# A change to a kernel

A Trainium2 kernel in raw Bass. Each change is traced through the code before it is run; then its result is given, and at the end why.

## The inputs

From the reference program:

~~~python
D_MODEL = 1024
BATCH = 1
SEQ = 256
DEPTH = 2
N_GROUPS = 4
GROUP_W = D_MODEL // N_GROUPS
EPS = 1e-6
MLSTM_HEADS = 4
MLSTM_DH = GROUP_W // MLSTM_HEADS
MLSTM_CONV = 4
MLSTM_CHUNK = 64
MLA_HEADS = 4
MLA_NOPE = 64
MLA_ROPE = 32
MLA_V = GROUP_W // MLA_HEADS
MLA_Q_RANK = 192
MLA_KV_RANK = 128
ROPE_BASE = 10000.0
Q_BLOCK = 128
GLA_HEADS = 4
GLA_DK = GROUP_W // (2 * GLA_HEADS)
GLA_DV = GROUP_W // GLA_HEADS
GLA_GATE_RANK = 16
GLA_TAU = 16.0
GLA_CHUNK = 64
CONV_CH = GROUP_W
CONV_WIDTH = 31
D_FF = 256 * ((8 * D_MODEL // 3 + 255) // 256)
N_EXPERTS = 8
TOP_K = 2
MOE_BLOCK = 256
N_DENSE = (DEPTH + 1) // 2
N_MOE = DEPTH // 2
IN_SPLITS = (
    2 * MLSTM_HEADS * MLSTM_DH,
    MLSTM_HEADS * MLSTM_DH,
    MLSTM_HEADS * MLSTM_DH,
    2 * MLSTM_HEADS,
    MLA_Q_RANK,
    MLA_KV_RANK,
    MLA_ROPE,
    GLA_HEADS * GLA_DK,
    GLA_HEADS * GLA_DK,
    GLA_HEADS * GLA_DV,
    GLA_HEADS * GLA_DV,
    GLA_GATE_RANK,
    2 * CONV_CH,
)
~~~

The reference program's inputs, by name, type and shape:

~~~text
x: float32 [1, 256, 1024]
positions: int32 [1, 256]
norm1_g: float32 [2, 1024]
w_in: float32 [2, 1024, 2680]
mlstm_conv_w: float32 [2, 4, 512]
mlstm_conv_b: float32 [2, 512]
mlstm_gate_b: float32 [2, 8]
mla_q_norm_g: float32 [2, 192]
mla_w_uq: float32 [2, 192, 384]
mla_kv_norm_g: float32 [2, 128]
mla_w_ukv: float32 [2, 128, 512]
gla_w_alpha: float32 [2, 16, 128]
gla_b_alpha: float32 [2, 128]
conv_w: float32 [2, 31, 256]
conv_b: float32 [2, 256]
conv_ln_g: float32 [2, 256]
conv_ln_b: float32 [2, 256]
fuse_g: float32 [2, 1024]
w_out: float32 [2, 1024, 1024]
norm2_g: float32 [2, 1024]
ffn_w_gate: float32 [1, 1024, 2816]
ffn_w_up: float32 [1, 1024, 2816]
ffn_w_down: float32 [1, 2816, 1024]
moe_router: float32 [1, 1024, 8]
moe_w_gate: float32 [1, 8, 1024, 2816]
moe_w_up: float32 [1, 8, 1024, 2816]
moe_w_down: float32 [1, 8, 2816, 1024]
final_norm_g: float32 [1024]
~~~

## The kernel

This version passes the check below. Parts that the changes do not touch are left out, as marked.

~~~python
import math
from contextlib import ExitStack
import numpy as np
import concourse.bass as bass
from concourse import mybir
F32 = mybir.dt.float32
F32R = mybir.dt.float32r
I32 = mybir.dt.int32
U32 = mybir.dt.uint32
ALU = mybir.AluOpType
ACT = mybir.ActivationFunctionType
AX_X = mybir.AxisListType.X
LN_EXP = "natural_log_exp_and_others"
P = 128
# ... lines 15 to 33 left out
IN_AT = {name: p for p, name in enumerate(IN_ORDER)}
# ... lines 35 to 45 left out
WIDE = 512
CHUNKS = 6
LAST = CHUNKS - 1
N_FFN = 33
def ffn_pieces():
    order = []
    for c in range(CHUNKS):
# ... lines 53 to 57 left out
FFN_AT = {key: n for n, key in enumerate(FFN_ORDER)}
# ... lines 59 to 63 left out
FILL_OF = [SLOT_OF[:n + 1].count(v) for n, v in enumerate(SLOT_OF)]
BEFORE_OF = [max([m for m in range(n) if SLOT_OF[m] == v], default=None) for n, v in enumerate(SLOT_OF)]
# ... lines 66 to 71 stand in the diff
LANDED = 16
ROWS_AT = 4
# ... lines 74 to 80 stand in the diff
N_JOBS = 8
EARLY_LOADS = ("x0_in", "x1_in", "norm1_in")
# ... lines 83 to 88 left out
    at = RING_PLACE[v]
# ... lines 90 to 98 left out
    def done(self, ins):
        self.n += 1
        ins.then_inc(self.sem, 1)
    def wait(self, lag=0):
        if self.n > lag:
            self.eng.wait_ge(self.sem, self.n - lag)
def build(nc, x, positions, norm1_g, w_in, mlstm_conv_w, mlstm_conv_b, mlstm_gate_b,
# ... lines 106 to 109 left out
    DEPTH, D, _ = w_in.shape
    S = x.shape[1]
    TT = S // P
    KD = D // P
# ... lines 114 to 116 left out
    E = moe_w_gate.shape[1]
# ... lines 118 to 126 left out
    def sb(name, shape, dt=F32, where=ctx):
        return where.enter_context(nc.sbuf_tensor(name, shape, dt))
    with ctx:
        with ExitStack() as part:
            sb("ring_0_to_4", [P, 5, PIECE], F32, part)
            with ExitStack() as first:
# ... lines 133 to 160 left out
        ident = sb("ident", [P, P])
# ... lines 162 to 167 left out
        with ExitStack() as part:
# ... lines 169 to 178 left out
            twin_w = sb("twin_w", [P, E], F32, part)
            twin_t = sb("twin_t", [P, E], F32, part)
        ctx.enter_context(nc.sbuf_tensor("keep_mask", [P, 3, P], F32))
        before = sb("before", [P, P])
# ... lines 183 to 206 left out
        turn = sb("turn", [P, 2, TT, 16])
# ... lines 208 to 235 left out
        wslot = sb("wslot", [P, 1])
# ... lines 237 to 251 left out
        keep_un = ctx.enter_context(nc.sbuf_tensor("keep_un", [P, TT, D], F32))
        with ExitStack() as part:
            y = sb("y", [P, TT, D], F32, part)
# ... lines 255 to 276 left out
        with ExitStack() as part:
            sg = sb("sg", [P, TT, WIDE], F32, part)
# ... lines 279 to 282 left out
            zeros = sb("zeros", [P, D], F32, part)
        with ExitStack() as part:
            rank_slot = sb("rank_slot", [P, PIECE], F32, part)
            raw_slots = sb("raw_slots", [P, 2, PIECE], F32, part)
            with ExitStack() as norms:
                norm_sq = sb("norm_sq", [P, D], F32, norms)
            fin_g = sb("fin_g", [P, D], F32, part)
            size_f = 4 * (1024 + 1024 + 4096 + 1024 - 96)
        ctx.enter_context(nc.sbuf_tensor("keep_b", [P, max(size_b, size_f) // 4 + 96], F32))
        with ExitStack() as part:
            with ExitStack() as rows:
                yrows = sb("yrows", [P, D], F32, rows)
                xrows = sb("xrows", [P, D], F32, rows)
# ... lines 296 to 299 left out
        with ExitStack() as part:
            with ExitStack() as rows:
# ... lines 302 to 309 stand in the diff
            job_rank = sb("job_rank", [P, TT, E], F32, part)
            over = sb("over", [P, LEVELS, E], F32, part)
# ... lines 312 to 320 left out
            jobs_i = sb("jobs_i", [P, OVER + 1], I32, part)
            by_slot = sb("by_slot", [P, 3, E], F32, part)
# ... lines 323 to 330 stand in the diff
        low = sb("low", [P, SPLIT, PIECE], F32R)
        tokens_d = nc.dram_tensor("token_rows", [S, D], F32, kind="Internal").ap()
        tokens_q = tokens_d.rearrange("r (q d) -> (r q) d", q=4)
        xrows_q = xrows[:, :].rearrange("p (j d) -> p j d", j=4)
        ones_at = [part[:, 768:1024].rearrange("p (t n) -> p t n", t=TT) for part in (yrows, xrows)]
        SLOT_ROW = P
        slots_d = nc.dram_tensor("slot_rows", [P * E, SLOT_ROW], F32, kind="Internal").ap()
        ZEROED = 16
        SLOTTED = 288
        bank = [ctx.enter_context(nc.psum_tensor(f"bank{i}", [P, 512], F32)) for i in range(8)]
# ... lines 341 to 353 left out
        UP_FIRST, GATE_FIRST = (6, 3), (2, 5)
        START_BANKS = (((2, 0, 1, 4), (3, 5, 7, 6)), ((0, 1, 4, 7), (3, 4, 7, 0)))
# ... lines 356 to 361 stand in the diff
        xT = spare[:, :, P:2 * P]
        by_quad = xs.rearrange("p (b k) (q c) -> p q b k c", b=2, q=4)
        pairs = spare[:, 0:4, P:2 * P].rearrange("p (t k) c -> p t k c", t=TT)
        sems = {}
        for name in (
# ... lines 367 to 379 left out
                "conf_n", "conf_ln", "conf_sig", "y_c", "out_half",
                                "silu_ready", "hid_ready", "hid_tr", "hTh_ready",
# ... lines 382 to 384 left out
                "gath_ready", "selT_ready", "yh_ready", "yl_ready",
                "scat_ready", "added", "scaled_ready", "row_ready", "tokens_written", "places_ready", "ones_ready", "rows_added", "out_ready", "end_moved",
# ... lines 387 to 417 left out
        def jobs(eng, big, half, finish):
            for j in range(E - 1):
                (half if j in HALF_JOBS else big)(j)
# ... lines 421 to 431 left out
        def place_of(j, p):
            return (N_FFN * j + p) % DEEP if isinstance(j, int) else OVER_PLACES[p % RING]
        def landed_of(j, p):
            if isinstance(j, int):
                return landed_before(place_of(j, p), N_FFN * j + p + 1)
            v = place_of(j, p)
            return OVER_TOTAL * j + (landed_before(v, N_JOBS * N_FFN) - OVER_TOTAL * N_JOBS + LANDED * (p // RING + 1))
# ... lines 439 to 506 stand in the diff
            def load(n, dst_src):
                if BEFORE_OF[n] is not None:
# ... lines 509 to 532 left out
            def load_ffn(n0, l, wg, wu, wd):
                for i, (kind, c) in enumerate(FFN_ORDER):
# ... lines 535 to 537 left out
                    if kind[0] == "d":
                        dst = slot(n).rearrange("p (f n) -> p f n", f=2)
                        src = wd.rearrange("(f p) n -> p f n", p=P)
                        f0 = 4 * c + 2 * int(kind[1])
                        load(n, [(dst[:, f:f + 1, :], src[:, f0 + f:f0 + f + 1, :]) for f in (0, 1)])
                    elif c < LAST:
                        dst = slot(n).rearrange("p (k n) -> p k n", k=4)
                        src = (wu if kind[0] == "u" else wg).rearrange("(k p) n -> p k n", p=P)
                        k0 = 4 * int(kind[1])
                        load(n, [(dst[:, k:k + 2, :], src[:, k0 + k:k0 + k + 2, c * WIDE:(c + 1) * WIDE]) for k in (0, 2)])
                    else:
                        dst = slot(n).rearrange("p (k n) -> p k n", k=4)
                        k0 = 0 if kind == "a" else 4
                        load(n, [(dst[:, :, g * 256:(g + 1) * 256],
                                  w.rearrange("(k p) n -> p k n", p=P)[:, k0:k0 + 4, c * WIDE:c * WIDE + 256])
                                 for g, w in enumerate((wg, wu))])
# ... lines 554 to 566 left out
            def expert(e, j):
# ... lines 568 to 570 left out
                for p, (kind, i) in enumerate(MOE_ORDER):
# ... lines 572 to 587 left out
                    else:
                        sp.wait_ge(s["rstd_ready"], 8)
                        sp.dma_start(fin_g[:, :], bc(final_norm_g.rearrange("(a d) -> a d", a=1), [P, D])).then_inc(s["fin_in"], 16)
# ... lines 591 to 596 left out
                    if isinstance(j, int) and g == N_JOBS * N_FFN - 1:
                        sp.dma_start(dst[:, 0:D], src[:, 0:D]).then_inc(moe_loaded[place_of(j, p)], 16)
                        sp.dma_start(dst[:, D:2 * D], src[:, D:2 * D]).then_inc(s["end_moved"], 16)
# ... lines 600 to 616 left out
            sp.dma_start(out[0, P:2 * P, 512:D], h[:, 1, 512:D]).then_inc(s["end_moved"], 16)
            sp.wait_ge(s["end_moved"], 16 * 4)
        @block.gpsimd
        def _(pool):
# ... lines 621 to 647 left out
            rows = lambda i, n: stage[i:i + n, 0, :]
# ... lines 649 to 692 left out
            part_of = cossin
            for l in range(DEPTH):
                n0 = LAYER_PIECES[l]
                def split_low(name):
                    n = n0 + IN_AT[name]
                    width = in_width(name)
# ... lines 699 to 750 left out
                for i, op in ((0, ALU.subtract), (1, ALU.add)):
                    out_ = slice(64 + 16 * i, 80 + 16 * i)
# ... lines 753 to 788 left out
            for j in range(E):
                pool.memset(job_at[:, j:j + 1], float(JOB_AT[j]))
                last = pool.memset(job_cap[:, j:j + 1], 32.0 * chunks_of(j))
# ... lines 792 to 795 left out
            for half in range(2):
                at = slice(512 * half, 512 * half + 512)
# ... lines 798 to 801 left out
            for q in range(4):
                chain.done(pool.memset(quarter[32 * q:32 * q + 32, :], float(q)))
# ... lines 804 to 809 left out
            for k, w in enumerate((w1, w2)):
# ... lines 811 to 819 left out
            for r in range(3):
                for a in range(4):
                    at = 32 * r + 8 * a
                    pool.dma_start(table[at:at + 8, :, :], by_rank[r, a, :, :, 0:4]).then_inc(s["tokens_in"], 16)
            pool.wait_ge(s["tokens_in"], SLOTTED)
            chain.done(pool.tensor_scalar(by_slot[0:96, 0, :], table[0:96, :, 2], -4.0, float(4 * S), ALU.mult, ALU.add))
            chain.done(pool.tensor_scalar(by_slot[0:96, 1, :], table[0:96, :, 2], -1.0, float(S), ALU.mult, ALU.add))
# ... lines 827 to 842 stand in the diff
            chain.wait()
            pool.tensor_scalar(quad_idx[:, :, :], by_part[:, :, 0, :], quarter[:, 0:1], None, ALU.add).then_inc(s["places_ready"], 1)
            pool.wait_ge(s["places_ready"], 2)
            def gather_rows(n):
# ... lines 847 to 850 left out
                chain.done(pool.memset(xrows_q[:, 0:chunks_of(n), :], 0.0))
                chain.wait()
                for r in range(chunks_of(n)):
# ... lines 854 to 858 left out
        def _(act):
            chain = Chain(act, s["act_chain"])
            def split_high(n, width=PIECE):
# ... lines 862 to 864 left out
                act.activation(high[:, n % SPLIT, 0:width], slot(n)[:, 0:width], ACT.Copy).then_inc(s["high_ready"], 1)
            def tile_rstd(t, k=None, squares=un, halves=False):
                if halves:
                    for i in range(2):
                        act.wait_ge(s["h_ready"], 4 * k + 2 * t + i + 1)
                        at = slice(i * 512, (i + 1) * 512)
                        chain.done(act.activation(squares[:, t, at], h[:, t, at], ACT.Square, accum_out=ss[:, t, i:i + 1]))
                    chain.wait()
                    chain.done(act.activation(ss[:, t, 1:2], ss[:, t, 1:2], ACT.Copy, scale=1.0 / D, bias=EPS))
                    bias = ss[:, t, 1:2]
                else:
                    if k is not None:
                        act.wait_ge(s["h_ready"], 4 * k + 2 * t + 2)
                    chain.done(act.activation(squares[:, t, :] if squares is un else squares, h[:, t, :], ACT.Square, accum_out=ss[:, t, 0:1]))
                    bias = epst[:, :]
                chain.wait()
                chain.done(act.activation(lnv[:, t, 0:1], ss[:, t, 0:1], ACT.Ln, bias=bias, scale=1.0 / D))
# ... lines 882 to 887 left out
            def tile_gains(k, first, t, banks, steps=range(4)):
                for g in steps:
                    act.wait_ge(s["norm_tr"], steps_before(k) + 4 * t + g + 1)
                    for i in range(2):
                        kd = 2 * g + i
                        last = act.activation(uTh[:, kd, t * P:(t + 1) * P], bank[banks[t][g]][:, i * P:(i + 1) * P],
                                              ACT.Copy, scale=col(first + kd))
# ... lines 895 to 917 left out
            def ffn(n0, start):
# ... lines 919 to 923 left out
                for c in range(CHUNKS):
# ... lines 925 to 930 left out
                    last.then_inc(s["silu_ready"], 1)
                    upto(at + (3 if c in (0, LAST) else 4))
                    act.wait_ge(s["hid_tr"], c + 1)
# ... lines 934 to 936 left out
                    last.then_inc(s["hTh_ready"], 1)
# ... lines 938 to 940 left out
            for l in range(DEPTH):
# ... lines 942 to 1147 left out
                if l == 0:
# ... lines 1149 to 1155 left out
                    act.preload_act_table(ACT.Silu)
# ... lines 1157 to 1166 left out
            def turn_half(t, half):
                act.wait_ge(s["h_ready"], 8 + 2 * t + half + 1)
                at = slice(64 * half, 64 * half + 64)
# ... lines 1170 to 1183 left out
            act.preload_act_table(ACT.Silu)
            def results(n):
# ... lines 1186 to 1190 left out
                if j in HALF_JOBS:
                    for i in range(2):
# ... lines 1193 to 1221 stand in the diff
                last.then_inc(s["x_act"], 1)
            def own_slots(j, weights):
                act.wait_ge(s["selT_tr"], j - (E - 2))
                act.activation(selT[:, :, :], bank[OWN_BANK][:, 0:2 * P].rearrange("p (t n) -> p t n", t=TT), ACT.Copy)
                act.activation(wslot[:, :], weights, ACT.Copy).then_inc(s["selT_ready"], 1)
# ... lines 1227 to 1236 stand in the diff
                    act.wait_ge(s["added"], 4 * j - 4 * (E - 1))
                    act.wait_ge(moe_loaded[UN_AT], landed_before(UN_AT, N_JOBS * N_FFN))
# ... lines 1239 to 1244 left out
                    act.wait_ge(s["xT_tr"], j)
                    x_out(x_of(j), P)
# ... lines 1247 to 1260 stand in the diff
            act.wait_ge(s["moe_in"], 32)
            x_out(x_of(0), 96)
# ... lines 1263 to 1267 left out
            act.preload_act_table(ACT.Silu)
# ... lines 1269 to 1272 left out
            for i, (t, half) in enumerate(LAST_ORDER):
                act.wait_ge(s["added"], 4 * n_jobs - (4 * E - 1 - i))
                at = slice(half * 512, (half + 1) * 512)
                chain.done(act.activation(squares[:, t, at], h[:, t, at], ACT.Square, accum_out=ss[:, t, half:half + 1]))
                chain.wait()
                if half == 0:
                    chain.done(act.activation(ss[:, t, 0:1], ss[:, t, 0:1], ACT.Copy, scale=1.0 / D, bias=EPS))
                else:
                    chain.done(act.activation(lnv[:, t, 0:1], ss[:, t, 1:2], ACT.Ln, bias=ss[:, t, 0:1], scale=1.0 / D))
# ... lines 1282 to 1289 left out
        def _(dve):
            chain = Chain(dve, s["dve_chain"])
            def split_low(n, width=PIECE):
                dve.wait_ge(s["high_ready"], n + 1)
                to = low[:, n % SPLIT, :]
                dve.tensor_tensor(to[:, 0:width], slot(n)[:, 0:width],
                                  high[:, n % SPLIT, 0:width].bitcast(F32), ALU.subtract).then_inc(s["low_ready"], 1)
            def normalize(l, t):
                dve.wait_ge(s["rstd_ready"], 4 * l + t + 1)
                for i in range(2):
                    at = slice(i * 512, (i + 1) * 512)
                    dve.tensor_scalar(un[:, t, at], h[:, t, at], rstd[:, t, 0:1], None, ALU.mult).then_inc(s["un_ready"], 1)
            def tile_gains(k, first, t, banks, steps=range(4)):
                for g in steps:
                    dve.wait_ge(s["uth_ready"], steps_before(k) + 4 * t + g + 1)
                    for i in range(2):
                        kd = 2 * g + i
                        at = slice(t * P, (t + 1) * P)
                        last = dve.scalar_tensor_tensor(
                            out=uTl[:, kd, at], in0=bank[banks[t][g]][:, i * P:(i + 1) * P], scalar=col(first + kd),
# ... lines 1310 to 1319 left out
            def ffn(n0, scale, start):
# ... lines 1321 to 1325 left out
                for c in range(CHUNKS):
# ... lines 1327 to 1329 left out
                    dve.wait_ge(s["silu_ready"], c + 1)
# ... lines 1331 to 1334 left out
                    last.then_inc(s["hid_ready"], 1)
                    upto(at + (3 if c in (0, LAST) else 4))
                    dve.wait_ge(s["hTh_ready"], c + 1)
# ... lines 1338 to 1361 left out
                    add_tile(1, DENSE_ACC[1], "piece_used", DENSE0 + N_FFN)
# ... lines 1363 to 1708 left out
            def column(n):
                return slice(n, n + 1) if isinstance(n, int) else bass.ds(n, 1)
# ... lines 1711 to 1722 left out
            def tokens_turned(n):
                dve.wait_ge(s["tokens_in"], 16 * before_of(n + 1, chunks_of) - 16 * chunks_of(0) + SLOTTED)
                if n > 1:
                    dve.wait_ge(s["piece_used"], used_of(n - 2, 2 * SEGS - 1))
                r = chunks_of(n)
                x = x_of(n)[:, :, 0:32 * r]
# ... lines 1729 to 1734 left out
            def gated(j, b, last):
                dve.wait_ge(s["silu_ready"], banks_before(j) + (b + 1))
                if b < last:
# ... lines 1738 to 1747 stand in the diff
                dve.tensor_scalar(yrows[64:P, 0:512], bank[ACC_BANKS[0]][64:P, :], wslot[64:P, :], None, ALU.mult).then_inc(s["yl_ready"], 1)
                for i, (t, half) in enumerate(LAST_ORDER):
                    dve.wait_ge(s["scat_ready"], 4 * n - (4 * E - 1 - i) + turns_before(E))
                    at = slice(half * 512, (half + 1) * 512)
                    dve.tensor_tensor(h[:, t, at], bank[SCATTER_BANKS[2 * t + half]][:, :], h[:, t, at],
                                      ALU.add).then_inc(s["added"], 1)
            def slot_tokens(j):
                if j > 1:
# ... lines 1756 to 1762 stand in the diff
                last.then_inc(s["ones_ready"], 1)
            def add_rows(j):
                dve.wait_ge(s["tokens_written"], 16)
                dve.wait_ge(s["scat_ready"], turns_before(j + 1))
                for t in range(TT):
                    for n_half in range(2):
                        at = slice(n_half * 512, n_half * 512 + 512)
                        last = dve.tensor_tensor(h[:, t, at], bank[SCATTER_BANKS[2 * t + n_half]][:, :], h[:, t, at], ALU.add)
                last.then_inc(s["rows_added"], 1)
            def big(j):
# ... lines 1773 to 1780 stand in the diff
                    tokens_turned(1)
            def half(j, kind="plain"):
                if kind == "over":
# ... lines 1784 to 1788 left out
                    x_out(x_of(j), P)
                else:
# ... lines 1791 to 1798 stand in the diff
            dve.wait_ge(s["moe_in"], 32)
            x_out(x_of(0), 96)
# ... lines 1801 to 1819 left out
            for t, half in ((0, 0), (0, 1), (1, 1)):
                at = slice(half * 512, (half + 1) * 512)
# ... lines 1822 to 1825 left out
        def _(pe):
# ... lines 1827 to 1831 left out
            def tile_transposes(k, t, source, sem, before, banks, steps=range(4)):
                for g in steps:
# ... lines 1834 to 1837 left out
                    for i in range(2):
                        last = pe.transpose(bank[b][:, i * P:(i + 1) * P], source[:, t, (2 * g + i) * P:(2 * g + i + 1) * P], ident[:, :])
                    last.then_inc(s["norm_tr"], 1)
            def fuse_transposes(l, at):
# ... lines 1842 to 1844 left out
                for i in range(2):
                    for t in range(TT):
                        last = pe.transpose(bank[b][:, i * S + t * P:i * S + (t + 1) * P],
                                            y[:, t, (2 * g + i) * P:(2 * g + i + 1) * P], ident[:, :])
                last.then_inc(s["norm_tr"], 1)
            def product(dst, terms):
                for i, ((ah, al), (bh, bl)) in enumerate(terms):
                    first, final = i == 0, i == len(terms) - 1
# ... lines 1853 to 1860 left out
            def ffn(n0, first_half, last_half):
# ... lines 1862 to 1878 left out
                def down(c, half_of, ts=range(TT), fs=(0, 1)):
                    n = n0 + FFN_AT[(f"d{half_of}", c)]
                    pe.wait_ge(s["hTl_ready"], c + 1)
                    pe.wait_ge(s["low_ready"], n + 1)
                    for i in fs:
                        f = 2 * half_of + i
                        for t in ts:
                            for half in range(2):
                                o = bank[DENSE_ACC[t][half]][:, :]
                                ah, al = hTh[:, f, t, :], hTl[:, f, t, :]
                                bh, bl = part(n, i * 1024 + half * 512, i * 1024 + half * 512 + 512)
                                pe.matmul(o, ah, bh, start=(c == 0 and f == 0), stop=False)
                                pe.matmul(o, ah, bl, start=False, stop=False)
                                last = pe.matmul(o, al, bh, start=False, stop=(c == LAST and f == 1))
                    if 1 in fs and TT - 1 in ts:
                        last.then_inc(s["piece_used"], 1)
                    return last
                def hidden_transposes(c):
                    pe.wait_ge(s["hid_ready"], c + 1)
                    for t in range(TT):
                        for f in range(blocks(c)):
                            last = pe.transpose(bank[GATE_BANKS[t]][:, f * P:(f + 1) * P], hid[:, t, f * P:(f + 1) * P], ident[:, :])
                    last.then_inc(s["hid_tr"], 1)
# ... lines 1902 to 1937 left out
                down(LAST, 0, (0,)).then_inc(s["out_half"], 1)
# ... lines 1939 to 1945 left out
            pe.transpose(bank[7][:, 0:P], stage[:, 2, :], ident[:, :]).then_inc(s["cols_tr"], 1)
            for l in range(DEPTH):
# ... lines 1948 to 2063 left out
                if l == 0:
# ... lines 2065 to 2067 left out
                    pe.transpose(bank[4][:, P:2 * P], stage[:, 1, :], ident[:, :]).then_inc(s["cols_tr"], 1)
# ... lines 2069 to 2090 left out
                pe.transpose(bank[6][:, S + P:2 * S], zl[:, 1, 72:200], ident[:, :]).then_inc(s["cq_tr"], 1)
# ... lines 2092 to 2267 left out
            for i, (b, out_) in enumerate(((5, "x_act"), (6, "x_dve"))):
                claim(b, out_, 1)
# ... lines 2270 to 2275 left out
            def gather(n):
                pe.wait_ge(s["sel_ready"], n - (E - 3))
                pe.wait_ge(moe_loaded[DEEP - 2], 32 * n + (landed_before(DEEP - 2, N_JOBS * N_FFN) - 32 * (E - 1)))
# ... lines 2279 to 2283 left out
            def gathered_transposes(n):
                pe.wait_ge(s["xs_ready"], 2 * n - 2 * (E - 1))
                for kd in range(KD):
                    last = pe.transpose(bank[5 + kd // 4][:, (kd % 4) * P:(kd % 4 + 1) * P], xs[:, kd, :], ident[:, :])
                last.then_inc(s["xT_tr"], 1)
            def finish(n):
                pe.wait_ge(s["rows_added"], E - 1)
                pe.wait_ge(s["selT_ready"], n - (E - 1))
                pe.wait_ge(s["yh_ready"], n - (E - 1))
                pe.wait_ge(s["yl_ready"], n - (E - 1))
                for t, n_half in LAST_ORDER:
                    rows = slice(64 * n_half, 64 * n_half + 64)
                    o = bank[SCATTER_BANKS[2 * t + n_half]][:, :]
                    pe.matmul(o, selT[rows, t, :], yrows[rows, 0:512], start=True, stop=True).then_inc(s["scat_ready"], 1)
            def rows_to_tokens(j, turn):
# ... lines 2299 to 2322 stand in the diff
                    pe.wait_ge(s["sel_ready"], 2)
                o = bank[OWN_BANK]
                for t in range(TT):
                    last = pe.transpose(o[:, t * P:(t + 1) * P], sel[:, t, :], ident[:, :])
                if over:
                    pe.wait_ge(s["wcol_ready"], j - (E - 1))
                    for t in range(TT):
# ... lines 2330 to 2369 stand in the diff
                for part in range(2):
# ... lines 2371 to 2408 stand in the diff
                if kind == "over":
                    pe.wait_ge(s["added"], 4 * j - 4 * (E - 1))
                    gather(j)
                    own_slots(j, True)
                    gathered_transposes(j)
                    pe.wait_ge(s["x_act"], j - (E - 2))
# ... lines 2415 to 2434 stand in the diff
        'mla_w_uq', 'mla_kv_norm_g', 'mla_w_ukv', 'gla_w_alpha', 'gla_b_alpha', 'conv_w', 'conv_b', 'conv_ln_g',
        'conv_ln_b', 'fuse_g', 'w_out', 'norm2_g', 'ffn_w_gate', 'ffn_w_up', 'ffn_w_down', 'moe_router',
        'moe_w_gate', 'moe_w_up', 'moe_w_down', 'final_norm_g']
def kernel(**inputs):
# ... lines 2439 to 2444 left out
    for name in _INS:
        a = _np.ascontiguousarray(inputs[name])
        arrays[f"in_{name}_dram"] = a
        args.append(nc.dram_tensor(f"in_{name}_dram", a.shape, _mybir.dt.from_np(a.dtype), kind="ExternalInput").ap())
    out = nc.dram_tensor("out_0_dram", inputs["x"].shape, _mybir.dt.from_np(_np.dtype("float32")), kind="ExternalOutput").ap()
# ... lines 2450 to 2452 left out
~~~

## The check

Each version is built for the chip and then run in the instruction-level simulator with its race detector on. The run must end, and the outputs must be finite and agree with the reference within bounds. A version can fail by a data race, a semaphore race, a deadlock, NaN or inf, wrong values, a read of memory that it has not written, or a refusal by the build. The simulator fills memory that was never written with NaN and refuses most reads of bytes that still belong to an earlier tile. The race detector takes semaphore waits and drains, with what follows from them, as order. Queue order serves between TensorE's matmuls and transposes, except in the row-tile case below; on another engine it does not order a compute instruction's write after an earlier compute instruction's read, whatever the distance. It also counts as data races, when nothing orders them, two engines on one PSUM bank and 32-partition quadrant, reads included; two matmuls from different row tiles of one tiling mode into one bank and quadrant; and two Pool instructions in which different Q7 cores both read or both write the same 16 partitions, the cores being counted from each operand's start partition. A wait on an engine's compute instruction covers its earlier compute instructions. Most reads of SBUF or PSUM bytes last written under another tensor's name are refused, padding included.

## Change 1, to the kernel above

~~~diff
--- before.py
+++ after.py
@@ -66,6 +66,8 @@
 assert len(FFN_ORDER) == N_FFN
 SEGS = 11
 SEG = 256
+SPANS = ((0, 5), (5, SEGS))
+STRIP = 64
 HALF_JOBS = (1, 4, 7)
 MOE_ORDER = [(kind, i) for kind in ("g", "u", "d") for i in range(SEGS)]
 assert len(MOE_ORDER) == N_FFN
@@ -74,7 +76,7 @@
 def chunks_of(j):
     return 2 if j in HALF_JOBS else 3
 def banks_of(j):
-    return 3 if j in HALF_JOBS else 5
+    return 2 * chunks_of(j)
 def before_of(j, count):
     return sum(count(m) for m in range(j))
 DEEP = 18
@@ -302,8 +304,8 @@
                 turned = sb("turned", [P, TT, KD, P], F32, rows)
                 scaled_rows = sb("scaled_rows", [P, TT, D], F32, rows)
             scaled = sb("scaled", [P, 512], F32, part)
-            act_out = sb("act_out", [P, 16 * P + 64], F32, part)
-            hidT = sb("hidT", [P, 17, P], F32, part)
+            act_out = sb("act_out", [P, 3 * SEGS * STRIP], F32, part)
+            hidT = sb("hidT", [P, 2 * SEGS, 96], F32, part)
             keys = sb("keys", [P, TT, JOBS + 1], F32, part)
             wts = sb("wts", [P, TT, JOBS], F32, part)
             spread = sb("spread", [P, TT, E, E], F32, part)
@@ -323,8 +325,6 @@
             by_part = sb("by_part", [P, 3, 3, E], F32, part)
             quad_idx = sb("quad_idx", [P, 3, E], U32, part)
             table = sb("table", [P, E, 4], F32, part)
-            pair_slot = sb("pair_slot", [P, 2, E], F32, part)
-            pair_part = sb("pair_part", [P, 2, E], F32, part)
         high = sb("high", [P, SPLIT, PIECE], F32R)
         with ExitStack() as part:
             low_raw = sb("low_raw", [P, SPLIT, PIECE], F32, part)
@@ -356,6 +356,7 @@
         SPLIT_BANKS = ((0, 1, 4, 2), (0, 1, 4, 7))
         DENSE_ACC = ((2, 3), (5, 6))
         ACC_BANKS = (5, 6)
+        GATE_AT = (0, 1, 2, 3, 4, 7)
         OWN_BANK = 7
         JOB_AT = (0, 1, 4, 5, 2, 6, 7, 3)
         xs = u32[:, :, P:2 * P]
@@ -439,68 +440,41 @@
         def moe_slot(j, p):
             return moe_slots[place_of(j, p)]
         def banks_before(j):
-            return CHUNKS + before_of(j, banks_of) if isinstance(j, int) else 3 * j + (CHUNKS + before_of(N_JOBS, banks_of) - 3 * N_JOBS)
+            return CHUNKS + before_of(j, banks_of) if isinstance(j, int) else 4 * j + (CHUNKS + before_of(N_JOBS, banks_of) - 4 * N_JOBS)
         def ends_before(j):
             if isinstance(j, int):
                 return before_of(j, lambda m: 2 * (banks_of(m) - 1))
-            return 4 * j + (before_of(N_JOBS, lambda m: 2 * (banks_of(m) - 1)) - 4 * N_JOBS)
+            return 6 * j + (before_of(N_JOBS, lambda m: 2 * (banks_of(m) - 1)) - 6 * N_JOBS)
         def results_before(j):
             return 2 * j
         def turns_of(j):
-            return 1 if j - 1 in HALF_JOBS else 4
+            return 1 if j - 1 in HALF_JOBS else 3
         def turns_before(j):
             return sum(turns_of(m) for m in range(1, j))
         def x_of(j):
             if not isinstance(j, int):
                 return spare[:, :, 0:P]
             return xT if j % 2 else spare[:, :, 0:P]
-        def bank_parts(j, b):
-            if isinstance(j, int) and j not in HALF_JOBS:
-                return [(0, 512, 2, P)] if b < 4 else [(0, 64, 0, P)]
-            return [(0, 512, 2, P)] if b < 2 else [(0, 256, 1, P), (256, 256 + P, 0, P)]
-        def row_runs(k, doubles):
+        def strips_of(j):
+            return chunks_of(j) if isinstance(j, int) else 2
+        def part_of(j, b):
+            span, r = divmod(b, strips_of(j))
+            i0, i1 = SPANS[span]
+            return r, i0, i1, slice(STRIP * (SEGS * r + i0), STRIP * (SEGS * r + i1))
+        def turns(k):
             runs = []
-            for m in range(doubles):
-                f = SEGS * k + 2 * m
-                runs += [(k, f, 1, 2 * m), (k, f + 1, 1, 2 * m + 1)] if f % 8 == 7 else [(k, f, 2, 2 * m)]
-            return runs + [(k, SEGS * k + sg, 1, sg) for sg in range(2 * doubles, SEGS)]
-        def places_of(sg, wide, whole):
-            at, width, shuts = SEG * (sg % 2), SEG * wide, wide == 2 or sg % 2 == 1
-            if whole and sg < 10:
-                tasks = [3 * (sg // 2) + r for r in range(3)]
-                return [(t // 4, 32 * (t % 4), 32, 32 * r, at, width, None, sg % 2 == 0, shuts) for r, t in enumerate(tasks)]
-            if whole:
-                return [(3, 96, 32, 32 * r, SEG * r, SEG, None, r == 0, r == 1) for r in range(2)] \
-                    + [(4, 32 * c, 32, 64, 0, 64, (c // 2, 64 * (c % 2)), True, True) for c in range(4)]
-            if sg < 8:
-                m = sg // 2
-                return [(m // 2, 64 * (m % 2), 64, 0, at, width, None, sg % 2 == 0, shuts)]
-            if sg < 10:
-                return [(2, 64 * (sg % 2), 64, 0, 0, SEG, None, True, False)]
-            return [(2, 64 * c, 64, 0, SEG, P, (c, 0), False, True) for c in range(2)]
-        def bank_ends(runs, whole):
-            ends = {}
-            for n, (k, f, wide, sg) in enumerate(runs):
-                for i, out_ in enumerate(places_of(sg, wide, whole)):
-                    ends[out_[0]] = last = (n, i)
-            return set(ends.values()) - {last}
-        def hidden_at(sg, r, part, whole):
-            if whole and sg < 10:
-                t = 3 * (sg // 2) + r
-                return 4 * (t // 4) + 2 * (sg % 2) + part, t % 4
-            if whole:
-                return ((12 + part, 3), (14 + part, 3), (16, part))[r]
-            if sg < 8:
-                return 4 * (sg // 4) + 2 * (sg % 2) + part, sg // 2 % 2
-            return (8 + part, sg - 8) if sg < 10 else (10, part)
+            for span, (i0, i1) in enumerate(SPANS):
+                cuts = [i0] + [i for i in range(i0 + 1, i1) if (SEGS * k + i) % 8 == 0] + [i1]
+                runs += [(k, span, a, b) for a, b in zip(cuts, cuts[1:])]
+            return runs
+        def by_half(ap):
+            return ap.rearrange("p (i s q) -> p i s q", s=2, q=32)
+        def by_pair(ap):
+            return ap.rearrange("p (i q s) -> p i s q", q=32, s=2)
         def slots_of(ap):
             return ap.rearrange("p (r a b) -> p r a b", a=4, b=8)
         def ranks_of(ap):
             return ap.rearrange("p (r b a) -> p r a b", b=8, a=4)
-        def by_block(ap, n):
-            return ap if n == 0 else ap.rearrange("p (i s q) -> p i s q", i=n, s=2)
-        def by_column(ap, n):
-            return ap if n == 0 else ap.rearrange("p (i q s) -> p i s q", i=n, s=2)
         block = ctx.enter_context(nc.Block())
         @block.sync
         def _(sp):
@@ -827,16 +801,10 @@
             chain.done(pool.tensor_copy(by_slot[0:96, 2, :], table[0:96, :, 0]))
             chain.done(pool.tensor_scalar(twin_t[0:64, :], table[0:64, :, 2], -1.0, float(S), ALU.mult, ALU.add))
             chain.done(pool.tensor_copy(twin_w[0:64, :], table[0:64, :, 0]))
-            chain.done(pool.tensor_scalar(pair_slot[0:64, 0, :], table[0:64, :, 2], -1.0, float(S), ALU.mult, ALU.add))
-            chain.done(pool.tensor_copy(pair_slot[0:64, 1, :], table[0:64, :, 0]))
             chain.wait()
             for r in range(3):
                 for q in range(4):
                     chain.done(pool.tensor_copy(by_part[32 * q:32 * q + 32, r, :, :], by_slot[32 * r:32 * r + 32, :, :]))
-            for r in range(2):
-                for q in range(2):
-                    at = 64 * r + 32 * q
-                    chain.done(pool.tensor_copy(pair_part[at:at + 32, :, :], pair_slot[32 * r:32 * r + 32, :, :]))
             for twin in (twin_t, twin_w):
                 for r in (0, 32):
                     chain.done(pool.tensor_copy(twin[64 + r:96 + r, :], twin[r:r + 32, :]))
@@ -1193,29 +1161,15 @@
                         at = slice(i * 256, (i + 1) * 256)
                         act.activation(yrows[:, at], bank[ACC_BANKS[0]][:, at], ACT.Copy, scale=twin_w[:, j:j + 1]).then_inc(s["row_ready"], 1)
                     return
-                act.activation(yrows[:, 0:512], bank[ACC_BANKS[0]][:, :], ACT.Copy, scale=pair_part[:, 1, j:j + 1]).then_inc(s["row_ready"], 1)
+                act.activation(yrows[:, 0:512], bank[ACC_BANKS[0]][:, :], ACT.Copy, scale=twin_w[:, j:j + 1]).then_inc(s["row_ready"], 1)
                 act.activation(yrows[:, 512:768], bank[ACC_BANKS[1]][:, 0:256], ACT.Copy, scale=by_part[:, 2, 2, j:j + 1]).then_inc(s["row_ready"], 1)
             def silu_bank(j, b, last):
                 if b < last:
                     act.wait_ge(s["bank_done"], ends_before(j) + (b + 1))
                 else:
                     act.wait_ge(s["piece_used"], used_of(j, SEGS - 1))
-                for lo, hi, n, rows in bank_parts(j, b):
-                    done = act.activation(by_block(act_out[0:rows, 512 * b + lo:512 * b + hi], n),
-                                          by_column(bank[b][0:rows, lo:hi], n), ACT.Silu)
-                done.then_inc(s["silu_ready"], 1)
-            def hidden_out(j, b):
-                act.wait_ge(s["hid_tr"], banks_before(j) + (b + 1))
-                if b == 4:
-                    for r in range(2):
-                        part = slice(64 * r, 64 * r + 64)
-                        last = act.activation(hidT[part, 16, 0:64].rearrange("p (s n) -> p s n", s=2),
-                                              bank[b][0:64, 0:P].rearrange("p (s h n) -> p h s n", s=2, h=2)[:, r, :, :], ACT.Copy)
-                    last.then_inc(s["hTh_ready"], 1)
-                    return
-                hi = bank_parts(j, b)[-1][1]
-                act.activation(hidT[:, 4 * b:4 * b + hi // P, :], bank[b][:, 0:hi].rearrange("p (f n) -> p f n", n=P),
-                               ACT.Copy).then_inc(s["hTh_ready"], 1)
+                r, i0, i1, at = part_of(j, b)
+                act.activation(by_half(act_out[:, at]), by_pair(bank[GATE_AT[b]][:, 0:STRIP * (i1 - i0)]), ACT.Silu).then_inc(s["silu_ready"], 1)
             def x_out(x, n):
                 for k in range(4):
                     last = act.activation(x[:, k, 0:n], bank[5][:, k * n:(k + 1) * n], ACT.Copy, scale=gains[:, k:k + 1])
@@ -1227,10 +1181,8 @@
             def big(j):
                 if j:
                     results(j)
-                for b in range(5):
-                    silu_bank(j, b, 4)
-                for b in range(5):
-                    hidden_out(j, b)
+                for b in range(6):
+                    silu_bank(j, b, 5)
             def half(j, kind="plain"):
                 if kind == "over":
                     act.preload_act_table(ACT.Silu)
@@ -1247,14 +1199,13 @@
                     own_slots(j, bank[OWN_BANK][:, 2 * P:2 * P + 1])
                 else:
                     results(j)
-                for b in range(3):
-                    silu_bank(j, b, 2)
+                for b in range(4):
+                    silu_bank(j, b, 3)
                 if kind == "last":
                     own_slots(j, twin_w[:, j:j + 1])
-                for b in range(3):
-                    hidden_out(j, b)
             def finish(n):
                 act.preload_act_table_set(LN_EXP)
+                act.wait_ge(s["selT_ready"], n - (E - 1))
                 act.wait_ge(s["piece_used"], N_FFN * n + MOE0)
                 act.activation(yrows[0:64, 0:512], bank[ACC_BANKS[0]][0:64, :], ACT.Copy, scale=wslot[0:64, :]).then_inc(s["yh_ready"], 1)
             act.wait_ge(s["first_T"], 1)
@@ -1738,10 +1689,11 @@
                     dve.wait_ge(s["bank_done"], ends_before(j) + (last + b + 1))
                 else:
                     dve.wait_ge(s["piece_used"], used_of(j, 2 * SEGS - 1))
-                for lo, hi, n, rows in bank_parts(j, b):
-                    part = by_block(act_out[0:rows, 512 * b + lo:512 * b + hi], n)
-                    done = dve.tensor_tensor(part, by_column(bank[b][0:rows, lo:hi], n), part, ALU.mult)
-                done.then_inc(s["hid_ready"], 1)
+                r, i0, i1, at = part_of(j, b)
+                dve.tensor_tensor(by_half(act_out[:, at]), by_pair(bank[GATE_AT[b]][:, 0:STRIP * (i1 - i0)]), by_half(act_out[:, at]),
+                                  ALU.mult).then_inc(s["hid_ready"], 1)
+                dve.wait_ge(s["hid_ready"], banks_before(j) + (b + 1))
+                dve.transpose(hidT[:, 2 * i0:2 * i1, 32 * r:32 * r + 32], act_out[:, at].rearrange("p (f n) -> p f n", n=32)).then_inc(s["hTh_ready"], 1)
             def finish(n):
                 dve.wait_ge(s["selT_ready"], n - (E - 1))
                 dve.wait_ge(s["piece_used"], N_FFN * n + MOE0)
@@ -1756,7 +1708,7 @@
                     dve.wait_ge(s["scat_ready"], turns_before(j))
                 else:
                     dve.wait_ge(s["places_ready"], 2)
-                tokens = [twin_t] if j - 1 in HALF_JOBS else [pair_part[:, 0, :], by_part[:, 2, 1, :]]
+                tokens = [twin_t] if j - 1 in HALF_JOBS else [twin_t, by_part[:, 2, 1, :]]
                 for ones_, token in zip(ones_at, tokens):
                     for t in range(TT):
                         last = dve.tensor_scalar(ones_[:, t, :], iota[:, :], token[:, j - 1:j], float(-P * t), ALU.subtract, ALU.is_equal)
@@ -1773,8 +1725,8 @@
                 if j:
                     tokens_turned(j + 1)
                     slot_tokens(j)
-                for b in range(5):
-                    gated(j, b, 4)
+                for b in range(6):
+                    gated(j, b, 5)
                 if j:
                     add_rows(j)
                 else:
@@ -1791,8 +1743,8 @@
                     if kind != "last":
                         tokens_turned(j + 1)
                     slot_tokens(j)
-                for b in range(3):
-                    gated(j, b, 2)
+                for b in range(4):
+                    gated(j, b, 3)
                 if kind != "over":
                     add_rows(j)
             dve.wait_ge(s["first_T"], 2)
@@ -2299,24 +2251,19 @@
                 out_ = lambda t, n_half: bank[SCATTER_BANKS[2 * t + n_half]]
                 if turn == 0:
                     pe.wait_ge(s["ones_ready"], j)
-                    pe.wait_ge(s["hTh_ready"], banks_before(j) + min(4, banks_of(j)))
+                    pe.wait_ge(s["hTh_ready"], banks_before(j) + banks_of(j))
                 else:
                     pe.wait_ge(s["scat_ready"], turns_before(j) + turn)
-                if turns_of(j) == 1:
+                if turn == 0:
                     for t in range(TT):
                         for n in range(2):
                             rows = slice(64 * n, 64 * n + 64)
-                            last = pe.matmul(out_(t, n)[:, :], ones_at[0][rows, t, :], yrows[rows, 0:512], start=True, stop=True)
-                elif turn < 2:
-                    for r in range(2):
-                        for n in range(2):
-                            t, rows = r ^ turn, slice(64 * r + 32 * n, 64 * r + 32 * n + 32)
-                            last = pe.matmul(out_(t, n)[:, :], ones_at[0][rows, t, :], yrows[rows, 0:512], start=turn == 0, stop=False)
+                            last = pe.matmul(out_(t, n)[:, :], ones_at[0][rows, t, :], yrows[rows, 0:512], start=True, stop=turns_of(j) == 1)
                 else:
                     for q in range(4):
                         t, rows = (q + turn) % 2, slice(32 * q, 32 * q + 32)
                         last = pe.matmul(out_(t, q // 2)[:, 256 * (q % 2):256 * (q % 2) + 256], ones_at[1][rows, t, :],
-                                         yrows[rows, 512:768], start=False, stop=turn == 3)
+                                         yrows[rows, 512:768], start=False, stop=turn == 2)
                 last.then_inc(s["scat_ready"], 1)
             def own_slots(j, over):
                 if not over:
@@ -2330,40 +2277,33 @@
                         last = pe.matmul(o[:, 2 * P:2 * P + 1], sel[:, t, :], wcol[:, t:t + 1],
                                          start=(t == 0), stop=(t == TT - 1))
                 last.then_inc(s["selT_tr"], 1)
-            def gates(j, kind, whole):
-                x = x_of(j)
-                runs = [run for k in range(KD) for run in row_runs(k, 5 if whole else 4)]
-                ends = bank_ends(runs, whole)
-                waited, arrived = set(), None
+            def gates(j, kind):
+                x, strips = x_of(j), strips_of(j)
                 if kind == "g" and isinstance(j, int) and j > 1:
                     pe.wait_ge(s["rows_added"], j - 1)
-                for n, (k, f, wide, sg) in enumerate(runs):
+                runs = [run for k in range(KD) for run in turns(k)]
+                for n, (k, span, i0, i1) in enumerate(runs):
+                    f = SEGS * k + i0
                     p = f // 8 + (SEGS if kind == "u" else 0)
-                    if p != arrived:
-                        arrived = p
+                    if f % 8 == 0 or n == 0:
                         pe.wait_ge(moe_loaded[place_of(j, p)], landed_of(j, p))
-                    part = moe_slot(j, p)[:, SEG * (f % 8):SEG * (f % 8 + wide)]
-                    if kind == "g" and k == 4 and sg == 0 and isinstance(j, int) and j == 0:
+                    if kind == "g" and k == 4 and i0 == 0 and isinstance(j, int) and j == 0:
                         pe.wait_ge(s["x_dve"], 1)
-                    for i, (b, lo, rows, slots, at, width, columns, opens, shuts) in enumerate(places_of(sg, wide, whole)):
-                        if kind == "u" and b not in waited:
-                            waited.add(b)
+                    columns = moe_slot(j, p).rearrange("p (i c n) -> p i c n", c=4, n=STRIP)[:, f % 8:f % 8 + i1 - i0]
+                    opens, shuts = i0 == SPANS[span][0], i1 == SPANS[span][1]
+                    at = slice(STRIP * (i0 - SPANS[span][0]), STRIP * (i1 - SPANS[span][0]))
+                    for r in range(strips):
+                        b = strips * span + r
+                        if kind == "u" and k == 0 and opens:
                             pe.wait_ge(s["silu_ready"], banks_before(j) + (b + 1))
-                        w = part if columns is None else part.rearrange("p (q s) -> p s q", s=2)[:, columns[0], columns[1]:columns[1] + width]
-                        last = pe.matmul(bank[b][lo:lo + rows, at:at + width], x[:, k, slots:slots + rows], w,
-                                         start=k == 0 and opens, stop=k == KD - 1 and shuts)
-                        if (n, i) in ends:
+                        for c in range(4):
+                            last = pe.matmul(bank[GATE_AT[b]][32 * c:32 * c + 32, at], x[:, k, 32 * r:32 * r + 32], columns[:, :, c, :],
+                                             start=k == 0 and opens, stop=k == KD - 1 and shuts)
+                        if k == KD - 1 and shuts and b + 1 < 2 * strips:
                             last.then_inc(s["bank_done"], 1)
-                    if n + 1 == len(runs) or runs[n + 1][1] // 8 > f // 8:
+                    if n + 1 == len(runs) or (SEGS * k + i1) % 8 == 0:
                         last.then_inc(s["piece_used"], 1)
-            def hidden_transposes(j, b):
-                pe.wait_ge(s["hid_ready"], banks_before(j) + (b + 1))
-                if b == 4:
-                    last = pe.transpose(bank[b][0:64, 0:P], act_out[:, 512 * b:512 * b + 64], ident[:, :])
-                for f in range(bank_parts(j, b)[-1][1] // P):
-                    last = pe.transpose(bank[b][:, P * f:P * f + P], act_out[:, 512 * b + P * f:512 * b + P * f + P], ident[:, :])
-                last.then_inc(s["hid_tr"], 1)
-            def down(j, i, whole, waited, in_two=False):
+            def down(j, i, waited, in_two=False):
                 p = 2 * SEGS + i
                 pe.wait_ge(moe_loaded[place_of(j, p)], landed_of(j, p))
                 w = moe_slot(j, p)
@@ -2371,38 +2311,35 @@
                     first, final = i == 0 and part == 0, i == SEGS - 1 and part == 1
                     if in_two and part == 1:
                         pe.wait_ge(s["end_moved"], 16)
-                    for r in range(3 if whole else 1):
-                        blk, c = hidden_at(i, r, part, whole)
-                        if blk // 4 not in waited:
-                            waited.add(blk // 4)
-                            pe.wait_ge(s["hTh_ready"], banks_before(j) + (blk // 4 + 1))
-                        if not whole:
+                    blk = 2 * i + part
+                    for r in range(strips_of(j)):
+                        b = strips_of(j) * (0 if i < SPANS[0][1] else 1) + r
+                        if b not in waited:
+                            waited.add(b)
+                            pe.wait_ge(s["hTh_ready"], banks_before(j) + (b + 1))
+                        strip = hidT[:, blk, 32 * r:32 * r + 32]
+                        if r < 2:
                             for n in range(2):
-                                last = pe.matmul(bank[ACC_BANKS[0]][64 * n:64 * n + 64, :], hidT[:, blk, 64 * c:64 * c + 64],
-                                                 w[:, D * part + 512 * n:D * part + 512 * n + 512], start=first, stop=final)
-                            continue
-                        for q in range(4 if r == 2 else 2):
-                            width = 256 if r == 2 else 512
-                            lo = 32 * q if r == 2 else 64 * r + 32 * q
-                            last = pe.matmul(bank[ACC_BANKS[r // 2]][lo:lo + 32, 0:width], hidT[:, blk, 32 * c:32 * c + 32],
-                                             w[:, D * part + width * q:D * part + width * (q + 1)], start=first, stop=final)
+                                lo = 64 * n + 32 * r
+                                last = pe.matmul(bank[ACC_BANKS[0]][lo:lo + 32, :], strip, w[:, D * part + 512 * n:D * part + 512 * n + 512],
+                                                 start=first, stop=final)
+                        else:
+                            for q in range(4):
+                                last = pe.matmul(bank[ACC_BANKS[1]][32 * q:32 * q + 32, 0:256], strip,
+                                                 w[:, D * part + 256 * q:D * part + 256 * q + 256], start=first, stop=final)
                 last.then_inc(s["piece_used"], 1)
             def big(j):
                 if j:
                     pe.wait_ge(s["xT_tr"], j)
                 else:
                     pe.wait_ge(s["x_act"], 1)
-                gates(j, "g", True)
-                gates(j, "u", True)
-                for b in range(4):
-                    hidden_transposes(j, b)
+                gates(j, "g")
+                gates(j, "u")
                 if j:
                     pe.wait_ge(s["row_ready"], results_before(j))
                 waited = set()
                 for i in range(SEGS):
-                    down(j, i, True, waited)
-                    if i == 0:
-                        hidden_transposes(j, 4)
+                    down(j, i, waited)
                     if j and 0 <= i - ROWS_AT < turns_of(j):
                         rows_to_tokens(j, i - ROWS_AT)
             def half(j, kind="plain"):
@@ -2415,20 +2352,18 @@
                     pe.wait_ge(s["x_dve"], j - (E - 2))
                 else:
                     pe.wait_ge(s["xT_tr"], j)
-                gates(j, "g", False)
+                gates(j, "g")
                 if kind == "last":
                     own_slots(j, False)
-                gates(j, "u", False)
-                for b in range(3):
-                    hidden_transposes(j, b)
+                gates(j, "u")
                 if kind != "over":
                     pe.wait_ge(s["row_ready"], results_before(j))
                 waited = set()
                 for i in range(SEGS):
-                    down(j, i, False, waited, in_two=kind == "last" and i == SEGS - 1)
+                    down(j, i, waited, in_two=kind == "last" and i == SEGS - 1)
                     if kind != "over" and 0 <= i - ROWS_AT < turns_of(j):
                         rows_to_tokens(j, i - ROWS_AT)
-            for b in (0, 1, 2, 3, 4):
+            for b in GATE_AT:
                 pe.wait_ge(*owner[b])
             jobs(pe, big, half, finish)
 _INS = ['x', 'positions', 'norm1_g', 'w_in', 'mlstm_conv_w', 'mlstm_conv_b', 'mlstm_gate_b', 'mla_q_norm_g',
~~~

### Trace

1. Hunks in order.
   - Constants: SPANS, STRIP; `banks_of` becomes 6 (big) or 4 (half).
   - Memory: act_out 2112 floats (unchanged size), hidT 2176 to 2112, pair_slot and pair_part gone.
   - GATE_AT = banks 0,1,2,3,4,7. Count helpers and layout helpers (`part_of`, `turns`, `by_half`, `by_pair`) replaced.
   - Pool: pair copies removed.
   - ACT: results scale by twin_w, one silu per bank, no hidden_out, new wait in `finish`.
   - DVE: `gated` adds a self-wait and a 32x32 transpose into hidT that increments hTh_ready. slot_tokens uses twin_t.
   - PE: three scatter turns, new gates and down, no hidden transposes, owner wait extended to bank 7.

2. Counts. A big job gives bank_done 5 for g and 5 for u, so `2 * (banks_of - 1)` = 10; a half gives 6. ACT waits b+1 up to 5, DVE starts at 6. The register form at j=8 gives `4*8 + CHUNKS + sum - 32`, equal to the integer form, and the 6*j form matches too. hTh_ready starts from CHUNKS = 6 ACT increments in the dense part. Does moving the incrementer to DVE mix increments? DVE executes `dve.wait_ge(s["hTh_ready"], c + 1)` for the dense chunks first, so its own increments follow.

3. Gate runs. k=0: (0,5), (5,8), (8,11). k=1: f 11..15, then f=16 starts span 1, a piece boundary closed by `(SEGS * k + i1) % 8 == 0`. k=7: f=77..79, 80..81, 82..87. Eleven piece_used increments result. The bank_done order is b=0,1,2 at i1=5 (f end 82, not a boundary) and 3,4 at i1=11; b=5 carries piece_used. No instruction carries both. Columns never pass index 8 of the 2048-wide piece.

4. Accumulation. At k=0 the first run of a span starts each quadrant 32c with start=True, clearing that bank and quadrant; run (8,11) has start=False and overwrites at clear bits. At most 6*64 = 384 columns. The Trainium skill's PSUM page gives the clear as bank by written quadrant, so c=0..3 do not disturb one another. The stop flag misses some columns at k=7; that page says it has no effect on the data. The moving operand has two free dims against a flat output of equal element count; nothing printed refuses it.

5. Layout. Bank partition 32c+slot, column 64(i-i0)+n, with i0 the first segment of the span, holds hidden 256i+64c+n. With n=2q+s, act_out holds it at 64i+32s+q. The block transpose puts it at hidT[32c+q, 2i+s, 32r+slot], which is hidden 256i+2p+s on partition p. The old path split each 256-wide segment as (q s), s=2, for the same down weights. Agreement holds.

6. Down output. For r<2, lo=64n+32r, so partition 64n+slot carries half n. twin_w and twin_t are filled in rows 0:64 and copied to 64:128, for all E columns, which matches. `finish` uses rows 64n likewise. Third strip: bank 6, quadrant q, 256 columns, scaled by by_part row 2 as before.

7. Scatter. Turn 0: row tile n writes only banks (0,n) and (1,n), start=True over 512 columns. Turn 1: q=0..3 go to banks (1,0), (0,0), (1,1), (0,1), four separate banks. Turn 2 swaps t. Between turns stands `scat_ready` at turns_before+turn. Each token tile and quarter is covered once. turns_of is 3 or 1, used by both turns_before and the ROWS_AT test.

8. Removed ordering. Is act_out of job j free when ACT writes job j+1? ACT waits on bank_done from PE work issued after down(j), which waited for every hTh_ready of j. The transpose that increments it has finished reading. hidT writes in j+1 wait for u matmuls behind down(j), and a wait on a PE instruction covers its earlier ones. In j+1 the gate banks are rewritten only after DVE's multiply of j, covered by the same hTh waits. The DVE write-then-read of act_out has the hid_ready wait between.

9. wslot on ACT: hidden_out used to stand between own_slots and `finish`. The added `act.wait_ge(s["selT_ready"], n - (E - 1))` gives 1 at n=8 and supplies the order.

10. Bank 7. In job 7, own_slots writes bank 7 while the half uses 0..3; job 6's readers were covered by down(6). ACT's own_slots read of bank 7 is no longer before hTh_ready. Would a scatter into bank 7 then race? SCATTER_BANKS is left out. The old turn 0 waited only for the first four gate banks, and the old owner loop omitted 7 though scatters began at job 1; both point to banks 0..3. Before `finish`, PE waits selT_ready. The suspicion stays unproved and unlikely. The first use of bank 7 is guarded by owner[7], whose table is also unprinted.

11. Overlay. hidT lies partly on scaled_rows bytes and is now written by DVE. The first DVE transpose needs the u matmuls to k=7, which needed all six silus, whose act_out range also crosses scaled_rows bytes. Its start is no earlier than those silus. Later small buffers shift by 64 floats against `high`; whether that crosses a guarded slot edge cannot be formed from the printed lines. The overlay's total space shrinks.

12. Legality and first reads. The multiply has one PSUM and one SBUF tensor input. The transpose is SBUF to SBUF, 32-wide blocks, shapes [P,10,32] and [P,12,32], all 128 partitions written. Half jobs read only r<2, both written. twin tensors are complete before places_ready, behind chain.wait.

13. Cycles: DVE does all its gating before add_rows; PE needs only hTh_ready, ones_ready and row_ready from earlier points. No loop forms.

14. Nothing found fails on the printed lines. The riskiest access is the DVE transpose into hidT, closed by the hid_ready self-wait and by down's hTh_ready waits; the unprinted bank 7 ownership is the residual doubt. The forecast is a pass.

Verdict before the run: it passes the check (chance of passing: 77 in 100).

### Result

The version passed the check. It also gave the right result on a Trainium2 chip.

## Why change 1 passed

A near version failed with a data race:

~~~text
RaceCondition: Single-core race (core 0)
READ(wslot) without proper synchronization with prior op WRITE(wslot) which is Activation instruction #463, but this READ is only synchronized with Activation instructions through #461.
Prior Instruction I-3060 : ACT Activation out=[dt.float32@wslot_set:[[1, 128], [1, 1]]] in=[dt.float32@twin_w_set+7:[[8, 128], [1, 1]], 0, 1, 0] func=ActivationFunctionType.Copy  update:S[selT_ready]++1
Current Instruction I-3063 : ACT Activation wait:S[piece_used]>=327 out=[dt.float32@yrows_set:[[1024, 64], [1, 512]]] in=[dt.float32@bank5_set:[[512, 64], [1, 512]], 0, dt.float32@wslot_set:[[1, 64], [1, 1]], 0] func=ActivationFunctionType.Copy  update:S[yh_ready]++1
~~~

From that version to this one:

~~~diff
--- before.py
+++ after.py
@@ -1206,4 +1206,5 @@
             def finish(n):
                 act.preload_act_table_set(LN_EXP)
+                act.wait_ge(s["selT_ready"], n - (E - 1))
                 act.wait_ge(s["piece_used"], N_FFN * n + MOE0)
                 act.activation(yrows[0:64, 0:512], bank[ACC_BANKS[0]][0:64, :], ACT.Copy, scale=wslot[0:64, :]).then_inc(s["yh_ready"], 1)
~~~

The place most easily broken is the last job's `wslot` on ACT. `own_slots` writes it with an activation that increments `selT_ready`, and `finish` then reads it as `scale=wslot[0:64, :]` on the same engine. The check's message shows that queue order did not serve as order for this pair.

In the passing kernel before the change, ACT's `hidden_out` stood after `own_slots` and incremented `hTh_ready`. PE's `down` waited for that count before its last `piece_used`. A wait on an engine's compute instruction covers its earlier compute instructions, so ACT's wait on `piece_used` in `finish` also covered the `wslot` write.

The change moves the `hTh_ready` increment to `dve.transpose`. DVE's chain back to ACT then runs through `silu_ready`, which comes before `own_slots`. The near version's message fits: the read, I-3063, is synchronized only through Activation #461 (likely the last silu), while the write is #463, I-3060. Its `piece_used` wait of 327 was present and did not help.

The added `act.wait_ge(s["selT_ready"], n - (E - 1))` waits on the very increment the message prints for I-3060. With n = 8 and E = 8 the value is 1. The rule comes from the check and the message. The transpose's own source is ordered by the `hid_ready` self-wait in `gated`.

The trace in hindsight. The forecast was right. Step 9 decided it: it names the added `selT_ready` wait and the value 1. Its account of the old order, "hidden_out used to stand between", is incomplete, since the order came from ACT incrementing `hTh_ready` ahead of `piece_used`. Step 13 is false in "PE needs only hTh_ready, ones_ready and row_ready": `down` also waits on `moe_loaded`, later scatter turns on `scat_ready`, and `gates` on `rows_added` and `silu_ready`. Step 14 ranked the `hidT` transpose first; the near run shows that `wslot` was the sharper risk. Steps 10 and 11 rested on the unprinted `SCATTER_BANKS`, `owner` and memory layout; the pass settles both doubts for the check.

To carry over. When a semaphore's increment moves from one engine to another, list every wait that relied on it to cover earlier instructions of the old engine, same-engine write-then-read pairs included, and check that each has another wait or an explicit drain.
